# A change to a kernel

A Trainium2 kernel in raw Bass. Each change is traced through the code before it is run; then its result is given, and at the end why.

## The inputs

From the reference program:

~~~python
D_MODEL = 1024
BATCH = 1
SEQ = 512
DEPTH = 1
CHUNK = 64
Q_BLOCK = 128
N_HEADS = 8
HEAD_DIM = 64
ATTN_WIDTH = N_HEADS * 2 * HEAD_DIM
POOL_WINDOWS = (2, 4, 8, 16)
POOL_GROUP = 128
N_POOL_GROUPS = len(POOL_WINDOWS)
POOL_WIDTH = N_POOL_GROUPS * POOL_GROUP
IN_WIDTH = 3 * ATTN_WIDTH + POOL_WIDTH
N_BRANCHES = 2
N_BUCKETS = 32
MAX_DISTANCE = 128
MEM_LEN = 256
X_HEADS = 4
X_HEAD_DIM = D_MODEL // X_HEADS
N_EXPERTS = 32
TOP_K = 4
D_FF = D_MODEL
SWIGLU_ALPHA = 1.702
SWIGLU_LIMIT = 7.0
MOE_BLOCK = 128
EPS = 1e-6
kernel_name = "hybrid_diffattn_pool_moe_chunk_causal"
_drawn_inputs = setup_inputs
def setup_inputs(seed: int = 0) -> dict:
    key = jax.random.key(seed)
    ks = iter(jax.random.split(key, 40))
    L = DEPTH
    f32 = jnp.float32
    def nrm(shape, scale):
        return jax.random.normal(next(ks), shape, f32) * scale
    def gain(shape):
        return 1.0 + nrm(shape, 0.05)
    return {
        "x": nrm((BATCH, SEQ, D_MODEL), 1.0),
        "mem": nrm((BATCH, MEM_LEN, D_MODEL), 1.0),
        "norm_mix_g": gain((L, D_MODEL)),
        "w_in": nrm((L, D_MODEL, IN_WIDTH), D_MODEL ** -0.5),
        "lambda_q1": nrm((L, HEAD_DIM), 0.1),
        "lambda_k1": nrm((L, HEAD_DIM), 0.1),
        "lambda_q2": nrm((L, HEAD_DIM), 0.1),
        "lambda_k2": nrm((L, HEAD_DIM), 0.1),
        "rel_bias": nrm((N_BUCKETS, N_HEADS), 0.5),
        "subln_g": gain((L, 2 * HEAD_DIM)),
        "w_attn_up": nrm((L, ATTN_WIDTH, D_MODEL), ATTN_WIDTH ** -0.5),
        "pool_mix": nrm((L, N_POOL_GROUPS, POOL_GROUP, POOL_GROUP), POOL_GROUP ** -0.5),
        "pool_scale": 1.0 + nrm((L, POOL_WIDTH), 0.1),
        "w_pool_up": nrm((L, POOL_WIDTH, D_MODEL), POOL_WIDTH ** -0.5),
        "w_gate": nrm((L, D_MODEL, N_BRANCHES * D_MODEL), D_MODEL ** -0.5),
        "b_gate": nrm((L, N_BRANCHES * D_MODEL), 0.1),
        "w_out": nrm((L, D_MODEL, D_MODEL), D_MODEL ** -0.5),
        "norm_x_g": gain((L, D_MODEL)),
        "norm_mem_g": gain((L, D_MODEL)),
        "w_xq": nrm((L, D_MODEL, D_MODEL), D_MODEL ** -0.5),
        "w_xkv": nrm((L, D_MODEL, 2 * D_MODEL), D_MODEL ** -0.5),
        "w_xo": nrm((L, D_MODEL, D_MODEL), D_MODEL ** -0.5),
        "norm_ffn_g": gain((L, D_MODEL)),
        "w_router": nrm((L, D_MODEL, N_EXPERTS), D_MODEL ** -0.5),
        "b_router": nrm((L, N_EXPERTS), 0.01),
        "w_gu": nrm((L, N_EXPERTS, D_MODEL, 2 * D_FF), D_MODEL ** -0.5),
        "b_gu": nrm((L, N_EXPERTS, 2 * D_FF), 0.01),
        "w_down": nrm((L, N_EXPERTS, D_FF, D_MODEL), D_FF ** -0.5),
        "b_down": nrm((L, N_EXPERTS, D_MODEL), 0.01),
        "final_norm_g": gain((D_MODEL,)),
    }
def setup_inputs(seed=0):
    import zlib
    import numpy as np
    out = dict(_drawn_inputs(seed))
    spreads = {}
    factors = {'norm_x_g': 4.396, 'b_gu': 8.0, 'b_down': 8.0}
    for name, (base, spread) in spreads.items():
        noise = np.random.default_rng([zlib.crc32(name.encode()), seed]).standard_normal(out[name].shape)
        drawn = base * np.exp(spread * noise) if base else spread * noise
        out[name] = __import__('jax').numpy.asarray(drawn.astype(out[name].dtype))
    for name, factor in factors.items():
        out[name] = (out[name] * factor).astype(out[name].dtype)
    return out
~~~

## The kernel

This version passes the check below. Parts that the changes do not touch are left out, as marked.

~~~python
import math
from contextlib import ExitStack
import concourse.bass as bass
from concourse import mybir
from concourse.alu_op_type import AluOpType as ALU
F32 = mybir.dt.float32
F32R = mybir.dt.float32r
BF16 = mybir.dt.bfloat16
I32 = mybir.dt.int32
U32 = mybir.dt.uint32
ACT = mybir.ActivationFunctionType
AX = mybir.AxisListType
P = 128
D = 1024
KT = D // P
T = 512
TT = T // P
# ... lines 18 to 20 left out
PAD = 16
# ... lines 22 to 24 left out
E = 32
TOPK = 4
CAP = 96
EXTRA = T * TOPK // CAP
BLOCKS = E + EXTRA + 1
# ... lines 30 to 35 left out
RING = 4
# ... lines 37 to 64 left out
CHUNKS, DENSE_UNITS = plan_chunks()
# ... lines 66 to 74 left out
    runs = []
# ... lines 76 to 84 left out
    at = 0
# ... lines 86 to 90 left out
def build(nc, A, out):
    with ExitStack() as ctx:
        def at(name, kb, shape, dt=F32):
            return nc.alloc_sbuf_tensor_at(name, shape, dt, offset=SB0 + int(kb * KB))
# ... lines 95 to 103 left out
        def sem(name):
            return ctx.enter_context(nc.semaphore(name))
# ... lines 106 to 129 left out
        X = at("X", 160, [P, TT, D])
# ... lines 131 to 145 left out
        zeros = at("zeros", 200, [P, D])
        junk_mem = at("junk_mem", 200, [P, D])
        junk_x = at("junk_x", 200, [P, D])
        qxT = at("qxT", 176, [P, KT, T])
        pT = at("pT", 192, [P, 2, 2, T])
# ... lines 151 to 161 left out
        sig = at("sig", 112, [CAP, D])
        lin = at("lin", 116, [CAP, D])
        hid = at("hid", 120, [CAP, D])
# ... lines 165 to 171 stand in the diff
        ones = small("ones", [P, P], BF16)
        lower = small("lower", [P, P], BF16)
        vecT = small("vecT", [P, 53])
# ... lines 175 to 189 left out
            late[0] += (size + 31) // 32 * 32
            return nc.alloc_sbuf_tensor_at(name, shape, dt, offset=SB0 + here)
        sel_gu = at("sel_gu", 182, [3 * E, CAP], BF16)
# ... lines 193 to 203 stand in the diff
        top8 = later("top8", [P, TT, 8])
        topi = later("topi", [P, TT, 8], U32)
        topif = later("topif", [P, TT, TOPK])
        hot = later("hot", [P, TT, TOPK, E])
# ... lines 208 to 212 left out
        base = later("base", [P, E])
        chosenb = later("chosenb", [P, TT, E], BF16)
        nth = later("nth", [P, TT, E])
        logitT = at("logitT", 202, [E, T])
        assert late[0] <= 204 * KB
        late[0] = 192 * KB
        picked = later("picked", [P, TT, TOPK, E])
        destf = later("destf", [P, TT * TOPK])
# ... lines 221 to 227 stand in the diff
        iota_s = at("iota_s", 150, [P, CAP])
        first_sel = at("first_sel", 140, [P, 2, TT, CAP])
        brt = at("brt", 149, [P, E])
        esum = at("esum", 149.25, [P, 2, TT])
        biasrep = at("biasrep", 152, [P, HEADS, RELW])
        vecs = at("vecs", 144, [53, P])
        lamrow = at("lamrow", 145, [P, 4, HD])
        lamjunk = at("lamjunk", 146.5, [P, 2, HD])
        relrow = at("relrow", 147, [P, E, HEADS])
# ... lines 237 to 245 stand in the diff
        act_emptied, dve_emptied = sem("act_emptied"), sem("dve_emptied")
        x_in = [sem(f"x_in{t}") for t in range(TT)]
        vecs_in, lam_in, rel_in, first_in, poolw_in, mem_in, x_again, wr_in = (
            sem(n) for n in ("vecs_in", "lam_in", "rel_in", "first_in", "poolw_in", "mem_in", "x_again", "wr_in"))
        gains_in, braw_in = sem("gains_in"), sem("braw_in")
        const_step, const_ready = sem("const_step"), sem("const_ready")
        chain = sem("chain")
        vec_ps, vec_ready = sem("vec_ps"), sem("vec_ready")
        sq_done, norm_ready, turned, turn_hi, turn_lo = (
            sem(n) for n in ("sq_done", "norm_ready", "turned", "turn_hi", "turn_lo"))
        lam_dots, lam_exp = sem("lam_dots"), sem("lam_exp")
        biasrep_ready, biasrep_out = sem("biasrep_ready"), sem("biasrep_out")
        bias_in, bias_masked = sem("bias_in"), sem("bias_masked")
        pool_ready, pool_ps, mix_ready, mix_hi, mix_lo = (
            sem(n) for n in ("pool_ready", "pool_ps", "mix_ready", "mix_hi", "mix_lo"))
        logits_ps, z_ready, neg_ready, exp_ready, w_ready, wT_ps, wT_ready, av_ps, av_read, asq_ready = (
            sem(n) for n in ("logits_ps", "z_ready", "neg_ready", "exp_ready", "w_ready", "wT_ps", "wT_ready",
                             "av_ps", "av_read", "asq_ready"))
        a_normed, aT_ps, aT_hi, aT_lo = (sem(n) for n in ("a_normed", "aT_ps", "aT_hi", "aT_lo"))
        merged_f, merged_h, merged_l = sem("merged_f"), sem("merged_h"), sem("merged_l")
        xl_ps, xneg, xexp, xp_ready, xpT_ps, xpT_ready, xo_ps, xo_hi, xo_lo = (
            sem(n) for n in ("xl_ps", "xneg", "xexp", "xp_ready", "xpT_ps", "xpT_ready", "xo_ps", "xo_hi", "xo_lo"))
        bias3_ready, hf_ready, hf_stored, hfT_ps, hfT_ready = (
            sem(n) for n in ("bias3_ready", "hf_ready", "hf_stored", "hfT_ps", "hfT_ready"))
        rl_ps, top_sub, top_exp, chosen_ready, rank_ps, count_ps, dest_ready, ctl_ready = (
            sem(n) for n in ("rl_ps", "top_sub", "top_exp", "chosen_ready", "rank_ps", "count_ps", "dest_ready",
                             "ctl_ready"))
        table_zeroed, table_filled, table_in = sem("table_zeroed"), sem("table_filled"), sem("table_in")
        late_const = sem("late_const")
        out_first, xo_first = sem("out_first"), sem("xo_first")
        rlT_ps, rlT_ready = sem("rlT_ps"), sem("rlT_ready")
        first_sel_ready, first_ps, first_ready = sem("first_sel_ready"), sem("first_ps"), sem("first_ready")
        zeros_ready = sem("zeros_ready")
        idx_copied, gathered, x_turned, x_hi, x_ready = (
            sem(n) for n in ("idx_copied", "gathered", "x_turned", "x_hi", "x_ready"))
        sel_gu_ready, sel_dn_ready, gu_biased, dn_biased = (
            sem(n) for n in ("sel_gu_ready", "sel_dn_ready", "gu_biased", "dn_biased"))
# ... lines 283 to 289 stand in the diff
        NORM_X, NORM_MEM, NORM_HX, NORM_FFN, NORM_OUT = range(5)
        SQ_BEFORE = {NORM_X: 0, NORM_MEM: TT, NORM_HX: TT + 2, NORM_FFN: 2 * TT + 2}
        W = {"q": (A["w_in"][0], 0), "k": (A["w_in"][0], D), "v": (A["w_in"][0], 2 * D), "u": (A["w_in"][0], 3 * D),
# ... lines 293 to 296 left out
        MAIN, TAIL = DENSE_UNITS - 4, DENSE_UNITS
# ... lines 298 to 304 left out
        def _(sp):
            for t in range(TT):
                sp.dma_start(x_raw[:, t, :], A["x"][0, t * P:(t + 1) * P, :]).then_inc(x_in[t], 16)
            sp.wait_ge(vecs_in, 16 * len(VEC_ROWS))
            def dense_unit(u):
                ch, half = UNITS[u]
                w, col = W[ch.name]
                if u >= RING:
                    sp.wait_ge(lo_done, u - RING + 1)
                src = w[half * 512:half * 512 + 512, col + ch.c * 512:col + ch.c * 512 + 512]
                dst = raw[:, u % RING, :].rearrange("p (k n) -> p k n", k=4)
                sp.dma_start(dst, src.rearrange("(k p) n -> p k n", p=P)).then_inc(raw_landed[u % RING], 16)
            for u in range(DENSE_UNITS):
                dense_unit(u)
            def gate_up_unit(e, k, m, lo_value=None):
                src = A["w_gu"][0][bass.ds(e, 1), k * P:(k + 1) * P, :].rearrange("a p n -> p (a n)")
                if lo_value is not None:
                    sp.wait_ge(lo_done, lo_value)
                sp.dma_start(raws[m % RAWS], src).then_inc(raw_landed[m % RAWS], 16)
            def down_unit(e, j, m, lo_value):
                src = A["w_down"][0][bass.ds(e, 1), 2 * j * P:(2 * j + 2) * P, :].rearrange(
                    "a (k p) n -> p (a k) n", p=P)
                sp.wait_ge(lo_done, lo_value)
# ... lines 328 to 331 left out
            sp.wait_ge(bias3_ready, 1)
# ... lines 333 to 336 left out
            with sp.Fori(1, E) as i:
                for k in range(KT):
                    gate_up_unit(i, k, k + 8, 12 * i + MAIN + k - RAWS + 1)
                for j in range(4):
                    down_unit(i - 1, j, j + 16, 12 * i + MAIN + 8 + j - RAWS + 1)
            for j in range(4):
                down_unit(E - 1, j, j + 8, 12 * E + MAIN + j - RAWS + 1)
            sp.wait_ge(ctl_ready, 1)
            n_over = sp.value_load(ctl[0:1, EXTRA:EXTRA + 1], min_val=0, max_val=EXTRA)
            with sp.If(n_over > 0):
                with sp.Fori(0, n_over) as n:
                    e = sp.value_load(ctl[0:1, bass.ds(n, 1)], min_val=0, max_val=E - 1)
                    for k in range(KT):
# ... lines 350 to 355 stand in the diff
            sp.wait_ge(out_stored, 16 * TT)
        @block.gpsimd
        def _(pool):
            g = nc.gpsimd
            g.memset(ones[:, :], 1.0).then_inc(const_step, 1)
            g.memset(ident[:, :], 0.0).then_inc(const_step, 1)
            pool.wait_ge(const_step, 2)
            g.affine_select(out=ident[:, :], in_=ident[:, :], compare_op=ALU.not_equal, fill=1.0, base=0,
                            pattern=[[-1, P]], channel_multiplier=1).then_inc(const_ready, 1)
            g.affine_select(out=lower[:, :], in_=ones[:, :], compare_op=ALU.is_gt, fill=0.0, base=0,
                            pattern=[[1, P]], channel_multiplier=-1).then_inc(const_ready, 1)
            pool.dma_start(relrow[:, :, :].rearrange("p b h -> p (b h)"), A["rel_bias"].rearrange(
                "(a b) h -> a (b h)", a=1).broadcast_to([P, E * HEADS])).then_inc(rel_in, 16)
            for n, name in enumerate(("lambda_q1", "lambda_k1", "lambda_q2", "lambda_k2")):
                pool.dma_start(lamrow[:, n, :], A[name][0:1, :].broadcast_to([P, HD])).then_inc(lam_in, 16)
            pool.dma_start(first16[:, :, :].rearrange("p g t -> p (g t)"), A["first_means"].broadcast_to([P, 4 * PAD])
# ... lines 372 to 382 left out
            for h in range(HEADS):
                if h >= 2:
                    pool.wait_ge(z_ready, 2 * TT * (h - 1))
                src = bass.AP(tensor=bias_rows.tensor, offset=h * P * RELW + P - 1, ap=[[RELW - 1, P], [1, T]])
                pool.dma_start(relbias[:, h % 2, :], src).then_inc(bias_in, 16)
                pool.wait_ge(bias_in, 16 * (h + 1))
                g.memset(relbias[0:CHUNK, h % 2, T - CHUNK:T], NEG).then_inc(bias_masked, 1)
            pool.wait_ge(av_ps, STEPS)
            g.memset(zeros[:, :], 0.0).then_inc(zeros_ready, 1)
# ... lines 392 to 396 left out
            pool.dma_start(X[:, :, :], A["x"][0].rearrange("(t p) d -> p t d", p=P)).then_inc(x_again, 16)
# ... lines 398 to 402 left out
            pool.dma_start(gain_ffn[:, :], A["norm_ffn_g"][0:1, :].broadcast_to([P, D])).then_inc(gains_in, 16)
            pool.dma_start(gain_out[:, :], A["final_norm_g"].rearrange("(a d) -> a d", a=1).broadcast_to([P, D])
# ... lines 405 to 418 stand in the diff
                   allow_small_or_imprecise_dtypes=True).then_inc(late_const, 1)
            g.memset(pick[:, :], 1.0).then_inc(const_step, 1)
            for n in range(3):
                pool.wait_ge(const_step, 4 + n)
# ... lines 423 to 433 stand in the diff
                                     in_offset=bass.IndirectOffsetOnAxis(ap=idx_cur[:, :], axis=0)
                                     ).then_inc(gathered, 16)
            def select(sel, e, ready, biased=None, used=None):
                pool.wait_ge(const_step, 7)
# ... lines 438 to 443 stand in the diff
                                     in_offset=bass.IndirectOffsetOnAxis(ap=first_idx[:, e:e + 1], axis=0)
                                     ).then_inc(gathered, 16)
            select(sel_gu, 0, sel_gu_ready)
            select(sel_dn, 0, sel_dn_ready)
            pool.wait_ge(hf_stored, 16 * TT)
            gather_first(0)
            pool.wait_ge(x_turned, 1)
# ... lines 451 to 470 stand in the diff
                with pool.Fori(E, n_over + E) as n:
                    e = pool.value_load(ctl[0:1, bass.ds(n - E, 1)], min_val=0, max_val=E - 1)
# ... lines 473 to 485 stand in the diff
            prepared = [0]
            def prep(u):
# ... lines 488 to 490 left out
                s.activation(whi[:, u % RING, :], raw[:, u % RING, :], ACT.Copy).then_inc(hi_done, 1)
# ... lines 492 to 500 left out
            def turn_evac(turn, base, hi, gcol):
                for k in range(KT):
                    act.wait_ge(turned, KT * turn + k + 1)
                    s.activation(hi[:, k, :], ps[:, (base + k) % 8, :], ACT.Copy, scale=vecT[:, gcol + k:gcol + k + 1]
                                 ).then_inc(turn_hi, 1)
            def read_chunk(ch, tile, last=4, extra=None, held_back=0):
# ... lines 507 to 509 left out
                for i in range(last):
                    ins = tile(i, ps[:, ch.bank + i, :])
                ins.then_inc(act_emptied, 1)
# ... lines 513 to 537 left out
            for it in range(STEPS + 4):
# ... lines 539 to 546 left out
                if 0 <= st < STEPS:
# ... lines 548 to 551 left out
                    s.activation(wtsT[:, st % 2, 0:kb, :], ps[:, 4 + st % 2, 0:kb * P].rearrange(
                        "p (k q) -> p k q", k=kb), ACT.Copy).then_inc(wT_ready, 1)
# ... lines 554 to 559 left out
                    s.activation(asq[:, :], qa[:, h, qt * P:(qt + 1) * P], ACT.Square,
                                 accum_out=ssa[:, TT * h + qt:TT * h + qt + 1]).then_inc(asq_ready, 1)
            for h in range(HEADS):
# ... lines 563 to 570 stand in the diff
            bg = vec_column("b_gate")
            for ch in OF["g0"]:
                read_chunk(ch, lambda i, b: s.activation(
                    branch[:, 4 * ch.c + i, :], b, ACT.Sigmoid, bias=vecT[:, bg + 4 * ch.c + i:bg + 4 * ch.c + i + 1]))
            for ch in OF["ya"]:
# ... lines 576 to 582 stand in the diff
                    gate1[:, 4 * ch.c + i, :], b, ACT.Sigmoid,
                    bias=vecT[:, bg + 8 + 4 * ch.c + i:bg + 8 + 4 * ch.c + i + 1]))
            gate1_evac(OF["g1"][0])
            mg = vec_column("norm_mem_g")
            for k in range(KT):
                act.wait_ge(turned, KT + k // 2 * 2 + 2)
                s.activation(mThi[:, k, :], ps[:, OF["mt"][0].bank + k // 2, k % 2 * MEM:(k % 2 + 1) * MEM], ACT.Copy,
                             scale=vecT[:, mg + k:mg + k + 1]).then_inc(turn_hi, 1)
# ... lines 591 to 594 left out
            for k in range(KT):
                act.wait_ge(merged_f, k + 1)
                s.activation(mergedhi[:, k, :], branch[:, k, :], ACT.Copy).then_inc(merged_h, 1)
            for ch in OF["xk"]:
                read_chunk(ch, lambda i, b: s.activation(kxT[:, 4 * ch.c + i, :], b[:, 0:MEM], ACT.Copy),
                           extra=(merged_l, KT))
            for ch in OF["xv"]:
                read_chunk(ch, lambda i, b: s.activation(vx[:, i, ch.c * 512:ch.c * 512 + 512], b, ACT.Copy), last=2)
# ... lines 603 to 612 left out
            def cross_out(h):
                for j in range(2):
                    act.wait_ge(xo_ps, 2 * h + j + 1)
                    s.activation(oThi[:, 2 * h + j, :], ps[:, 4 + j, :], ACT.Copy).then_inc(xo_hi, 1)
            for it in range(XH * TT + 1):
# ... lines 618 to 622 left out
                if 0 <= st < XH * TT:
# ... lines 624 to 627 left out
                    s.activation(pT[:, h % 2, :, qt * P:(qt + 1) * P], ps[:, 2 + st % 2, 0:MEM].rearrange(
                        "p (k q) -> p k q", k=2), ACT.Copy).then_inc(xpT_ready, 1)
# ... lines 630 to 639 left out
            for t in range(TT):
                act.wait_ge(hf_ready, t + 1)
                act.dma_start(hf_rows[t * P:(t + 1) * P, :], hf_tile[t]).then_inc(hf_stored, 16)
            for k in range(KT):
                act.wait_ge(hfT_ps, k + 1)
                s.activation(hfT[:, k, :], ps[:, (OF["xo"][0].bank + k) % 8, :], ACT.Copy).then_inc(hfT_ready, 1)
            act.wait_ge(rlT_ps, 1)
            s.activation(logitT[:, :], ps[0:E, OF["xo"][0].bank, :], ACT.Copy).then_inc(rlT_ready, 1)
            prep_to(DENSE_UNITS + RING)
            act.wait_ge(top_sub, 1)
            s.activation(gatew[:, :], gatew[:, :], ACT.Exp).then_inc(top_exp, 1)
            def hi(m, raw_value, used_value):
                act.wait_ge(raw_landed[m % RAWS], raw_value)
                act.wait_ge(unit_used, used_value)
                s.activation(whi[:, m % RING, :], raws[m % RAWS], ACT.Copy).then_inc(hi_done, 1)
            def gate(i1):
                act.wait_ge(glu_ready, i1)
                s.activation(sig[:, :], glu[:, :], ACT.Sigmoid, scale=ALPHA).then_inc(sig_ready, 1)
            def x_part(i1):
                act.wait_ge(x_turned, i1)
                s.activation(xhi[:, :, :], ps[:, 6:8, :].rearrange("p b (k n) -> p (b k) n", n=P)[:, :, 0:CAP], ACT.Copy
                             ).then_inc(x_hi, 1)
            def a_part(i1):
# ... lines 663 to 675 stand in the diff
                if j == 11:
                    gate(1)
                    x_part(2)
                hi(j, moe_landed(j), U + j - RING + 1)
            def block(i, last=False):
                for j in range(4, 12):
                    if j == 7:
                        a_part(i + 0)
                    hi(j + 8, 32 * i + (moe_landed(j + 8) - 32), 12 * i + (MAIN + j - RING + 1))
                gate(i + 1)
                x_part(i + 2)
                for j in range(12, 16):
# ... lines 688 to 699 stand in the diff
                with act.Fori(0, n_over) as n:
                    for j in range(8):
                        hi(j, 32 * n + moe_landed(12 * E + j), 12 * n + (TAIL + 12 * E + j - RING + 1))
                    gate(n + (E + 1))
                    x_part(n + (E + 2))
# ... lines 705 to 713 stand in the diff
                    act.wait_ge(sq_done, 3 * TT + 2 + t)
                s.activation(junk_out[:, :], X[:, t, :], ACT.Square, accum_out=stat[:, NORM_OUT, t:t + 1]
                             ).then_inc(sq_done, 1)
        @block.vector
        def _(dve):
# ... lines 719 to 721 left out
            def link(ins):
                links[0] += 1
                ins.then_inc(chain, 1)
                dve.wait_ge(chain, links[0])
# ... lines 726 to 742 left out
            def norm(which, tiles, dst, src):
                dve.wait_ge(sq_done, SQ_BEFORE[which] + tiles[-1] + 1)
                rstd(stat[:, which, tiles[0]:tiles[-1] + 1], D)
                for t in tiles:
                    v_.tensor_scalar(dst(t), src(t), stat[:, which, t:t + 1], None, ALU.mult).then_inc(norm_ready, 1)
# ... lines 748 to 756 left out
            v_.tensor_scalar(gsub, vecT[:, sub:sub + 1], 1.0 - LAM_INIT, None, ALU.mult).then_inc(vec_ready, 1)
# ... lines 758 to 763 left out
            for n in range(2):
                ins = v_.tensor_tensor_reduce(lamjunk[:, n, :], lamrow[:, 2 * n, :], lamrow[:, 2 * n + 1, :], 1.0, 0.0,
                                              ALU.mult, ALU.add, lam4[:, n:n + 1])
            ins.then_inc(lam_dots, 1)
# ... lines 768 to 770 left out
            for i in range(3):
                ins = v_.memset(padded[i][:, 0:PAD], 0.0)
# ... lines 773 to 777 left out
            for g, w in enumerate(WINDOWS):
                cur, spare = 0, [1, 2]
                ins = v_.tensor_copy(padded[0][:, PAD:], ps[:, ch.bank + g, :])
                if g == len(WINDOWS) - 1:
                    ins.then_inc(dve_emptied, 1)
# ... lines 783 to 801 left out
            for g in range(4):
                dve.wait_ge(pool_ps, g + 1)
                v_.tensor_scalar(mixT[:, g, :], ps[:, OF["pm"][0].bank + g, :], vecT[:, pcol + g:pcol + g + 1], None,
                                 ALU.mult).then_inc(mix_ready, 1)
            dve.wait_ge(mix_ready, 4)
            v_.memset(newton[:, 0, 0:1], 0.0).then_inc(dve_emptied, 1)
            for it in range(STEPS + 3):
                if it < STEPS:
# ... lines 810 to 813 left out
                    for m in range(2):
                        v_.tensor_tensor_reduce(zexp[:, b, m, 0:n], ps[:, 2 * b + m, 0:n], relbias[:, h % 2, T - n:T],
                                                1.0, -3e38, ALU.add, ALU.max, att[:, b, m:m + 1]).then_inc(z_ready, 1)
                    dve.wait_ge(z_ready, 2 * it + 2)
                    v_.tensor_scalar(att[:, b, 2:4], att[:, b, 0:2], -1.0, None, ALU.mult).then_inc(neg_ready, 1)
                st = it - 1
                if 0 <= st < STEPS:
# ... lines 821 to 827 left out
                    v_.scalar_tensor_tensor(out=wts[:, b, 0:n], in0=zexp[:, b, 0, 0:n], scalar=att[:, b, 6:7],
                                            in1=zexp[:, b, 1, 0:n], op0=ALU.mult, op1=ALU.add).then_inc(w_ready, 1)
# ... lines 830 to 837 left out
            for h in range(HEADS):
                o = qa[:, h, :].rearrange("p (q d) -> p q d", q=TT)
                v_.tensor_tensor(o, o, ssa[:, h * TT:(h + 1) * TT].unsqueeze(2).broadcast_to([P, TT, P]),
                                 ALU.mult).then_inc(a_normed, 1)
# ... lines 842 to 851 left out
            for ch in OF["ya"]:
                dve.wait_ge(act_emptied, OF["g0"][ch.c].emptied)
                dve.wait_ge(unit_used, ch.end_unit)
                for i in range(4):
                    c = branch[:, 4 * ch.c + i, :]
                    ins = v_.tensor_tensor(c, ps[:, ch.bank + i, :], c, ALU.mult)
                ins.then_inc(dve_emptied, 1)
# ... lines 859 to 863 left out
            for k in range(KT):
                dve.wait_ge(turn_hi, KT + k // 2 * 2 + 2)
                ins = v_.scalar_tensor_tensor(
                    out=mTlo[:, k, :], in0=ps[:, OF["mt"][0].bank + k // 2, k % 2 * MEM:(k % 2 + 1) * MEM],
                    scalar=vecT[:, mg + k:mg + k + 1], in1=mThi[:, k, :].bitcast(F32), op0=ALU.mult, op1=ALU.subtract)
            ins.then_inc(dve_emptied, 1)
            prep_to(OF["g1"][-1].end_unit + RING)
            for ch in OF["yb"]:
                dve.wait_ge(act_emptied, OF["g1"][ch.c].emptied)
                dve.wait_ge(unit_used, ch.end_unit)
                for i in range(4):
                    c = gate1[:, 4 * ch.c + i, :]
                    ins = v_.tensor_tensor(c, ps[:, ch.bank + i, :], c, ALU.mult)
                ins.then_inc(dve_emptied, 1)
                dve.wait_ge(dve_emptied, ch.emptied)
                prep_to(ch.end_unit + RING)
                for i in range(4):
                    k = 4 * ch.c + i
                    v_.tensor_tensor(branch[:, k, :], branch[:, k, :], gate1[:, k, :], ALU.add).then_inc(merged_f, 1)
# ... lines 883 to 888 left out
            def residual(half, ch, first_done, count):
# ... lines 890 to 893 left out
                for i in range(2):
                    x = X[:, 2 * half + i, :]
                    ins = v_.tensor_tensor(x, ps[:, ch.bank + 2 * i:ch.bank + 2 * i + 2, :].rearrange(
                        "p b n -> p (b n)"), x, ALU.add)
                ins.then_inc(dve_emptied, 1)
# ... lines 899 to 910 left out
            for it in range(XH * TT + 1):
# ... lines 912 to 916 left out
                if 0 <= st < XH * TT:
                    dve.wait_ge(xexp, st + 1)
                    link(v_.reciprocal(xst[:, st % 4, 2:3], xst[:, st % 4, 1:2]))
                    v_.tensor_scalar(ex[:, st % 4, :], ex[:, st % 4, :], xst[:, st % 4, 2:3], None,
                                     ALU.mult).then_inc(xp_ready, 1)
# ... lines 922 to 934 left out
            for half in range(2):
# ... lines 936 to 938 left out
                for t in (2 * half, 2 * half + 1):
                    v_.scalar_tensor_tensor(out=hf_tile[t], in0=X[:, t, :], scalar=stat[:, NORM_FFN, t:t + 1],
                                            in1=gain_ffn[:, :], op0=ALU.mult, op1=ALU.mult).then_inc(hf_ready, 1)
# ... lines 942 to 948 left out
            def x_part(i1):
                dve.wait_ge(x_hi, i1)
                v_.tensor_tensor(xlo[:, :, :], ps[:, 6:8, :].rearrange("p b (k n) -> p (b k) n", n=P)[:, :, 0:CAP],
                                 xhi[:, :, :].bitcast(F32), ALU.subtract).then_inc(x_ready, 1)
            def a_part(i1):
                dve.wait_ge(a_hi, i1)
                v_.tensor_tensor(alo[:, :, :], ps[:, 6:8, :].rearrange("p b (k n) -> p (b k) n", n=P)[:, :, 0:CAP],
                                 ahi[:, :, :].bitcast(F32), ALU.subtract).then_inc(a_ready, 1)
            def gate(i1, used_value):
                dve.wait_ge(unit_used, used_value)
# ... lines 959 to 962 left out
                dve.wait_ge(glu_ready, i1)
                dve.wait_ge(gu_read, i1)
                v_.scalar_tensor_tensor(out=lin[:, :], in0=lin[:, :], scalar=1.0, in1=glu[:, :], op0=ALU.add,
                                        op1=ALU.mult).then_inc(t_ready, 1)
                dve.wait_ge(t_ready, i1)
                dve.wait_ge(sig_ready, i1)
                v_.tensor_tensor(hid[:, :], lin[:, :], sig[:, :], ALU.mult).then_inc(hid_ready, 1)
            dve.wait_ge(rl_ps, 1)
            link(v_.tensor_tensor(logit[:, :, :], ps[:, OF["xo"][0].bank + 1, 0:TT * E].rearrange("p (t e) -> p t e", t=TT),
                                  brt[:, :].unsqueeze(1).broadcast_to([P, TT, E]), ALU.add))
            for t in range(TT):
                ins = v_.max(top8[:, t, :], logit[:, t, :])
            link(ins)
            for t in range(TT):
                ins = v_.max_index(topi[:, t, :], top8[:, t, :], logit[:, t, :])
            link(ins)
            gw = gatew[:, :].rearrange("p (t k) -> p t k", t=TT)
# ... lines 980 to 986 stand in the diff
                                      [P, TT * TOPK, E]), ALU.is_equal))
            link(v_.tensor_reduce(chosen[:, :, :], hot[:, :, :, :].rearrange("p t k e -> p t e k"), AX.X, ALU.add
# ... lines 989 to 993 left out
            for e in range(2):
                for t in range(TT):
                    v_.tensor_scalar(first_sel[:, e, t, :], iota_s[:, :], rank[:, t, e:e + 1], chosen[:, t, e:e + 1],
                                     ALU.is_equal, ALU.mult).then_inc(first_sel_ready, 1)
# ... lines 998 to 1004 left out
            own = base
# ... lines 1006 to 1021 left out
            for j in range(3, (T - 1) // CAP + 1):
                link(v_.scalar_tensor_tensor(out=nth[:, :, :], in0=rank[:, :, :], scalar=float(j * CAP),
                                             in1=nth[:, :, :], op0=ALU.is_ge, op1=ALU.add))
            link(v_.tensor_tensor(nth[:, :, :], nth[:, :, :], over[:, :, :], ALU.add))
            link(v_.tensor_tensor(over[:, :, :], over[:, :, :], base[:, :].unsqueeze(1).broadcast_to([P, TT, E]),
                                  ALU.mult))
            link(v_.tensor_tensor(over[:, :, :], over[:, :, :], iota_e[:, :].unsqueeze(1).broadcast_to([P, TT, E]),
                                  ALU.add))
            link(v_.scalar_tensor_tensor(out=over[:, :, :], in0=nth[:, :, :], scalar=float(1 - CAP * BLOCKS),
                                         in1=over[:, :, :], op0=ALU.mult, op1=ALU.add))
            link(v_.scalar_tensor_tensor(out=rank[:, :, :], in0=rank[:, :, :], scalar=float(BLOCKS),
                                         in1=over[:, :, :], op0=ALU.mult, op1=ALU.add))
            for t in range(TT):
                ins = v_.tensor_tensor(picked[:, t, :, :], hot[:, t, :, :],
                                       rank[:, t, :].unsqueeze(1).broadcast_to([P, TOPK, E]), ALU.mult)
            link(ins)
            link(v_.tensor_reduce(destf[:, :], picked[:, :, :, :].rearrange("p t k e -> p (t k) e"), AX.X, ALU.add))
            v_.tensor_copy(dest[:, :], destf[:, :]).then_inc(dest_ready, 1)
# ... lines 1040 to 1046 stand in the diff
            link(v_.tensor_scalar(ctlf[:, 0:EXTRA], ctlf[:, 0:EXTRA], float(E - 1), None, ALU.min))
            link(v_.tensor_copy(ctlf[:, EXTRA:EXTRA + 1], upto[:, 16 + E - 1:16 + E]))
            v_.tensor_copy(ctl[0:1, :], ctlf[0:1, :]).then_inc(ctl_ready, 1)
# ... lines 1050 to 1055 left out
            def block(i, last=False):
                for j in range(4, 12):
                    if j == 7:
                        a_part(i + 0)
                    lo(j + 8, 12 * i + (MAIN + j + 1))
                gate(i + 1, 12 * i + (MAIN + 8))
                x_part(i + 2)
                for j in range(12, 16):
                    if last and j == 13:
                        a_part(i + 1)
                    lo(j + 8, 12 * i + (MAIN + j + 1))
            with dve.Fori(1, E - 1) as i:
# ... lines 1068 to 1070 left out
            with dve.If(n_over > 0):
                with dve.Fori(0, n_over) as n:
                    for j in range(8):
                        lo(j, 12 * n + (TAIL + 12 * E + j + 1))
                    gate(n + (E + 1), 12 * n + (TAIL + 12 * E + 8))
                    x_part(n + (E + 2))
                    for j in range(8, 12):
# ... lines 1078 to 1091 stand in the diff
                for tt in (t, t + 1):
                    v_.scalar_tensor_tensor(out=fin[:, tt, :], in0=X[:, tt, :],
                                            scalar=stat[:, NORM_OUT, tt:tt + 1], in1=gain_out[:, :],
                                            op0=ALU.mult, op1=ALU.mult).then_inc(fin_ready, 1)
        @block.tensor
        def _(pe):
            t_ = nc.tensor
            def split_product(dst, first, second, start, stop):
                t_.matmul(dst, first[0], second[0], start=start, stop=False)
                t_.matmul(dst, first[0], second[1], start=False, stop=False)
                return t_.matmul(dst, first[1], second[0], start=False, stop=stop)
# ... lines 1103 to 1106 left out
            def dense(ch, act_hi, act_lo, feature_major, ready=None, n=T, tiles=4):
                free_banks(ch)
                kts = 4 * ch.units
                for half in range(ch.units):
                    u = ch.first_unit + half
                    if ready:
                        pe.wait_ge(ready[0], ready[1][half])
                    pe.wait_ge(lo_done, u + 1)
                    for kk in range(4):
                        k = 4 * half + kk
                        for i in range(tiles):
                            if feature_major:
# ... lines 1119 to 1121 left out
                                dst = ps[:, ch.bank + i, 0:n]
                            else:
# ... lines 1124 to 1126 left out
                                dst = ps[:, ch.bank + i, :]
# ... lines 1128 to 1149 left out
            def turn(base, src, ready, before, done, second=None):
                for pair in range(2):
                    for k0 in (0, KT // 2):
                        if pair == 0 and k0 and second is not None:
                            pe.wait_ge(*second)
                        for t in (2 * pair, 2 * pair + 1):
                            pe.wait_ge(ready, before + t + 1)
# ... lines 1157 to 1163 left out
            t_.transpose(ps[:, 6, 0:53], vecs[:, :], ident[0:53, 0:53]).then_inc(vec_ps, 1)
# ... lines 1165 to 1312 left out
            def turn_x(i1, free=None):
                pe.wait_ge(gathered, 16 * i1)
# ... lines 1315 to 1320 left out
            def turn_a(i1, free):
                pe.wait_ge(hid_ready, i1)
# ... lines 1323 to 1327 left out
            def gate_up(i1, first_lo, free=None, halfway=None):
                pe.wait_ge(sel_gu_ready, i1)
# ... lines 1330 to 1333 left out
                mm.then_inc(gu_biased, 1)
                pe.wait_ge(x_ready, i1)
# ... lines 1336 to 1345 left out
            def down(i1, first_lo, free=None):
                pe.wait_ge(sel_dn_ready, i1)
                if free is not None:
                    pe.wait_ge(y_copied, free)
# ... lines 1350 to 1352 left out
                mm.then_inc(dn_biased, 1)
                pe.wait_ge(a_ready, i1)
# ... lines 1355 to 1402 left out
~~~

## The check

Each version is built for the chip and then run in the instruction-level simulator with its race detector on. The run must end, and the outputs must be finite and agree with the reference within bounds. A version can fail by a data race, a semaphore race, a deadlock, NaN or inf, wrong values, a read of memory that it has not written, or a refusal by the build. The simulator fills memory that was never written with NaN and refuses most reads of bytes that still belong to an earlier tile.

## Change 1, to the kernel above

~~~diff
--- before.py
+++ after.py
@@ -165,7 +165,8 @@
         ahi = at("ahi", 124, [P, KT, CAP], F32R)
         alo = at("alo", 136, [P, KT, CAP], F32R)
         ybuf = at("ybuf", 140, [CAP, D])
-        parts = at("parts", 0, [P, TT * TOPK, D])
+        added = at("added", 0, [P, TT, D])
+        mark = at("mark", 183.0625, [1, 1])
         junk_out = at("junk_out", 96, [P, D])
         fin = at("fin", 112, [P, TT, D])
         ident = small("ident", [P, P])
@@ -193,11 +194,14 @@
         sel_dn = at("sel_dn", 182.25, [3 * E, CAP], BF16)
         pick = at("pick", 182.5, [96, E], BF16)
         idx_cur = at("idx_cur", 182.75, [CAP, 1], I32)
-        slots = at("slots", 183, [CAP, BLOCKS], I32)
+        ycur = at("ycur", 183, [CAP, 2], I32)
+        ygate = at("ygate", 183, [CAP, 2])
+        slots = at("slots", 192, [CAP, BLOCKS, 2], I32)
         dest = at("dest", 183.25, [P, TT * TOPK], I32)
         gatew = at("gatew", 183.375, [P, TT * TOPK])
         ctl = at("ctl", 183.5, [1, EXTRA + 1], I32)
-        tok = at("tok", 183.625, [P, TT], I32)
+        entry = at("entry", 183.875, [P, TT * TOPK, 2], I32)
+        entry_gate = at("entry_gate", 183.875, [P, TT * TOPK, 2])
         tokf = at("tokf", 183.6875, [P, TT])
         first_idx = at("first_idx", 183.75, [CAP, 2], I32)
         logit = later("logit", [P, TT, E])
@@ -221,7 +225,7 @@
         assert late[0] <= 196 * KB
         tail_le = at("tail_le", 144, [P, EXTRA, E])
         ctlf = at("ctlf", 146.75, [P, EXTRA + 1])
-        zero_rows = at("zero_rows", 147.75, [BLOCKS, CAP], I32)
+        empty = at("empty", 150.5, [CAP, BLOCKS, 2], I32)
         iota_e = at("iota_e", 148.25, [P, E])
         over_base = at("over_base", 148.5, [P, E])
         iota_j = at("iota_j", 148.75, [P, EXTRA])
@@ -237,9 +241,9 @@
         first16 = at("first16", 198.5, [P, 4, PAD])
         poolw = at("poolw", 200, [P, 4, P])
         ps = ctx.enter_context(nc.psum_tensor("ps", [P, 8, 512], F32))
-        hf_rows = nc.dram_tensor("hf_rows", [T, D], F32, kind="Internal").ap()
-        slot_table = nc.dram_tensor("slot_table", [CAP * BLOCKS, 1], I32, kind="Internal").ap()
-        y_rows = nc.dram_tensor("y_rows", [CAP * BLOCKS, D], F32, kind="Internal").ap()
+        hf_rows = nc.dram_tensor("hf_rows", [T + CAP, D], F32, kind="Internal").ap()
+        slot_table = nc.dram_tensor("slot_table", [CAP * BLOCKS, 2], I32, kind="Internal").ap()
+        moe_rows = nc.dram_tensor("moe_rows", [T + CAP, D], F32, kind="Internal").ap()
         bias_rows = nc.dram_tensor("bias_rows", [HEADS, P, RELW], F32, kind="Internal").ap()
         raw_landed = [sem(f"raw_landed{i}") for i in range(RAWS)]
         hi_done, lo_done, unit_used = sem("hi_done"), sem("lo_done"), sem("unit_used")
@@ -283,7 +287,8 @@
         glu_ready, gu_read, sig_ready, t_ready, hid_ready, a_turned, a_hi, a_ready = (
             sem(n) for n in ("glu_ready", "gu_read", "sig_ready", "t_ready", "hid_ready", "a_turned",
                              "a_hi", "a_ready"))
-        y_copied, y_stored, moe_done = sem("y_copied"), sem("y_stored"), sem("moe_done")
+        rows_zeroed, ycur_ready, gate_ready = sem("rows_zeroed"), sem("ycur_ready"), sem("gate_ready")
+        y_copied, y_added, moe_done = sem("y_copied"), sem("y_added"), sem("moe_done")
         part_in = [sem(f"part_in{t}") for t in range(TT)]
         fin_sq, fin_ready, out_stored = sem("fin_sq"), sem("fin_ready"), sem("out_stored")
         block = ctx.enter_context(nc.Block())
@@ -350,6 +355,9 @@
                         gate_up_unit(e, k, k, 12 * n + (TAIL + 12 * E + k - RAWS + 1))
                     for j in range(4):
                         down_unit(e, j, j + 8, 12 * n + (TAIL + 12 * E + 8 + j - RAWS + 1))
+            sp.wait_ge(moe_done, 1)
+            for t in range(TT):
+                sp.dma_start(added[:, t, :], moe_rows[t * P:(t + 1) * P, :]).then_inc(part_in[t], 16)
             for t in range(TT):
                 sp.wait_ge(fin_ready, t + 1)
                 sp.dma_start(out[0, t * P:(t + 1) * P, :], fin[:, t, :]).then_inc(out_stored, 16)
@@ -405,14 +413,17 @@
                            ).then_inc(gains_in, 16)
             pool.wait_ge(bias3_ready, 1)
             pool.dma_start(brt[:, :], A["b_router"][0:1, :].broadcast_to([P, E])).then_inc(gains_in, 16)
-            g.memset(zero_rows[:, :], 0).then_inc(const_step, 1)
+            g.memset(mark[:, :], 0.0)
+            g.memset(empty[:, :, 1], 0).then_inc(const_step, 1)
+            g.iota(empty[:, :, 0], [[0, BLOCKS]], base=T, channel_multiplier=1).then_inc(late_const, 1)
             g.iota(iota_e[:, :], [[1, E]], base=0, channel_multiplier=0,
                    allow_small_or_imprecise_dtypes=True).then_inc(late_const, 1)
             g.iota(over_base[:, :], [[-1, E]], base=E - 1, channel_multiplier=0,
                    allow_small_or_imprecise_dtypes=True).then_inc(late_const, 1)
             g.iota(iota_j[:, :], [[1, EXTRA]], base=0, channel_multiplier=0,
                    allow_small_or_imprecise_dtypes=True).then_inc(late_const, 1)
-            g.iota(tok[:, :], [[P, TT]], base=0, channel_multiplier=1).then_inc(late_const, 1)
+            g.iota(entry[:, :, 0].rearrange("p (t k) -> p t k", t=TT), [[P, TT], [0, TOPK]], base=0, channel_multiplier=1
+                   ).then_inc(late_const, 1)
             g.iota(tokf[:, :], [[P, TT]], base=0, channel_multiplier=1,
                    allow_small_or_imprecise_dtypes=True).then_inc(late_const, 1)
             g.iota(iota_s[:, :], [[1, CAP]], base=0, channel_multiplier=0,
@@ -423,11 +434,14 @@
                 g.affine_select(out=pick[E * n:E * n + E, :], in_=pick[E * n:E * n + E, :], compare_op=ALU.is_equal,
                                 fill=0.0, base=0, pattern=[[-1, E]], channel_multiplier=1).then_inc(const_step, 1)
             pool.wait_ge(const_step, 7)
-            pool.dma_start(slot_table.rearrange("(b s) a -> b (s a)", s=CAP), zero_rows[:, :]).then_inc(table_zeroed, 16)
+            pool.wait_ge(late_const, 7)
+            pool.dma_start(slot_table.rearrange("(s b) a -> s (b a)", b=BLOCKS), empty[:, :, :].rearrange("s b a -> s (b a)")
+                           ).then_inc(table_zeroed, 16)
             def gather(block_column, copied, turned_before):
                 pool.wait_ge(table_in, 16)
                 pool.wait_ge(x_turned, turned_before)
-                g.tensor_copy(idx_cur[:, :], slots[:, bass.ds(block_column, 1)]).then_inc(idx_copied, 1)
+                g.tensor_copy(idx_cur[:, :], slots[:, bass.ds(block_column, 1), 0]).then_inc(idx_copied, 1)
+                pool.wait_ge(rows_zeroed, 16 * (TT + 2))
                 pool.wait_ge(hf_stored, 16 * TT)
                 pool.wait_ge(idx_copied, copied)
                 g.indirect_dma_start(out=xg[:, :], out_offset=None, in_=hf_rows,
@@ -438,6 +452,17 @@
                 if used is not None:
                     pool.wait_ge(biased, used)
                 g.tensor_copy(sel[:, :], pick[:, bass.ds(e, 1)].broadcast_to([3 * E, CAP])).then_inc(ready, 1)
+            def add_rows(block_column, ready, before=None):
+                if before is not None:
+                    pool.wait_ge(y_added, before)
+                g.tensor_copy(ycur[:, :], slots[:, bass.ds(block_column, 1), :].rearrange("s b a -> s (b a)")
+                              ).then_inc(ycur_ready, 1)
+                pool.wait_ge(rows_zeroed, 16 * (TT + 2))
+                pool.wait_ge(y_copied, ready)
+                pool.wait_ge(ycur_ready, ready)
+                g.tensor_tensor(mark[:, :], mark[:, :], mark[:, :], ALU.max)
+                g.indirect_dma_start(out=moe_rows, out_offset=bass.IndirectOffsetOnAxis(ap=ycur[:, 0:1], axis=0),
+                                     in_=ybuf[:, :], in_offset=None, compute_op=ALU.add).then_inc(y_added, 16)
             def gather_first(e):
                 pool.wait_ge(first_ready, e + 1)
                 g.indirect_dma_start(out=xg[:, :], out_offset=None, in_=hf_rows,
@@ -451,20 +476,28 @@
             gather_first(1)
             select(sel_gu, 1, sel_gu_ready, gu_biased, 1)
             pool.wait_ge(table_zeroed, 16)
-            pool.wait_ge(late_const, 6)
             pool.wait_ge(dest_ready, 1)
+            pool.wait_ge(gate_ready, 1)
             for n in range(TT * TOPK):
                 g.indirect_dma_start(
                     out=slot_table, out_offset=bass.IndirectOffsetOnAxis(ap=dest[:, n:n + 1], axis=0),
-                    in_=tok[:, n // TOPK:n // TOPK + 1], in_offset=None).then_inc(table_filled, 16)
+                    in_=entry[:, n, :], in_offset=None).then_inc(table_filled, 16)
             pool.wait_ge(table_filled, 16 * TT * TOPK)
-            pool.dma_start(slots[:, :], slot_table.rearrange("(s b) a -> s (b a)", b=BLOCKS)).then_inc(table_in, 16)
+            pool.dma_start(slots[:, :, :].rearrange("s b a -> s (b a)"), slot_table.rearrange("(s b) a -> s (b a)", b=BLOCKS)
+                           ).then_inc(table_in, 16)
             gather(2, 1, 2)
             select(sel_dn, 1, sel_dn_ready, dn_biased, 1)
-            with pool.Fori(2, E) as i:
+            select(sel_gu, 2, sel_gu_ready, gu_biased, 2)
+            gather(3, 2, 3)
+            add_rows(0, 1)
+            select(sel_dn, 2, sel_dn_ready, dn_biased, 2)
+            with pool.Fori(3, E) as i:
                 select(sel_gu, i, sel_gu_ready, gu_biased, i + 0)
                 gather(i + 1, i, i + 1)
+                add_rows(i - 2, i - 1, 16 * i - 32)
                 select(sel_dn, i, sel_dn_ready, dn_biased, i + 0)
+            add_rows(E - 2, E - 1, 16 * (E - 2))
+            add_rows(E - 1, E, 16 * (E - 1))
             pool.wait_ge(ctl_ready, 1)
             n_over = pool.value_load(ctl[0:1, EXTRA:EXTRA + 1], min_val=0, max_val=EXTRA)
             with pool.If(n_over > 0):
@@ -473,13 +506,10 @@
                     select(sel_gu, e, sel_gu_ready, gu_biased, n + 0)
                     select(sel_dn, e, sel_dn_ready, dn_biased, n + 0)
                     gather(n + 1, n, n + 1)
-            pool.wait_ge(moe_done, 1)
-            for t in range(TT):
-                for k in range(TOPK):
-                    n = t * TOPK + k
-                    g.indirect_dma_start(out=parts[:, n, :], out_offset=None, in_=y_rows,
-                                         in_offset=bass.IndirectOffsetOnAxis(ap=dest[:, n:n + 1], axis=0)
-                                         ).then_inc(part_in[t], 16)
+                    add_rows(n, n + 1, 16 * n)
+                    pool.wait_ge(y_added, 16 * n + 16)
+            pool.wait_ge(y_added, 16 * E)
+            g.memset(mark[:, :], 0.0).then_inc(moe_done, 1)
         @block.scalar
         def _(act):
             s = nc.scalar
@@ -563,8 +593,10 @@
                 act.wait_ge(aT_ps, h + 1)
                 s.activation(aThi[:, h, :], ps[:, (OF["g0"][0].bank + h) % 8, :], ACT.Copy, scale=gsub).then_inc(aT_hi, 1)
             act.wait_ge(zeros_ready, 1)
-            act.dma_start(y_rows.rearrange("(s b) d -> s b d", b=BLOCKS)[:, E:, :],
-                          zeros[0:CAP, :].unsqueeze(1).broadcast_to([CAP, BLOCKS - E, D])).then_inc(y_stored, 16)
+            for t in range(TT):
+                act.dma_start(moe_rows[t * P:(t + 1) * P, :], zeros[:, :]).then_inc(rows_zeroed, 16)
+            act.dma_start(moe_rows[T:, :], zeros[0:CAP, :]).then_inc(rows_zeroed, 16)
+            act.dma_start(hf_rows[T:, :], zeros[0:CAP, :]).then_inc(rows_zeroed, 16)
             for i in range(4):
                 s.activation(mixhi[:, i, :], mixT[:, i, :], ACT.Copy).then_inc(mix_hi, 1)
             prep_to(OF["v"][-1].end_unit + RING)
@@ -576,7 +608,7 @@
                 act.wait_ge(dve_emptied, ch.emptied)
                 prep_to(ch.end_unit + RING)
             act.wait_ge(mem_in, 16 * (MEM // P))
-            act.wait_ge(y_stored, 16)
+            act.wait_ge(rows_zeroed, 16 * (TT + 2))
             squares(NORM_MEM, range(MEM // P), lambda t: mem_raw[:, t, :], junk_mem[:, :])
             def gate1_evac(ch):
                 read_chunk(ch, lambda i, b: s.activation(
@@ -663,13 +695,11 @@
                 act.wait_ge(a_turned, i1)
                 s.activation(ahi[:, :, :], ps[:, 6:8, :].rearrange("p b (k n) -> p (b k) n", n=P)[:, :, 0:CAP], ACT.Copy
                              ).then_inc(a_hi, 1)
-            def store(i0, i1, used_value, stored_value):
-                act.wait_ge(y_stored, stored_value)
+            def weigh(i1, used_value):
+                act.wait_ge(ycur_ready, i1)
                 act.wait_ge(unit_used, used_value)
-                s.activation(ybuf[:, :], ps[0:CAP, 4:6, :].rearrange("p b n -> p (b n)"), ACT.Copy).then_inc(y_copied, 1)
-                dst = y_rows.rearrange("(s b) d -> s b d", b=BLOCKS)[:, bass.ds(i0, 1), :].rearrange("s a d -> s (a d)")
-                act.wait_ge(y_copied, i1)
-                act.dma_start(dst, ybuf[:, :]).then_inc(y_stored, 16)
+                s.activation(ybuf[:, :], ps[0:CAP, 4:6, :].rearrange("p b n -> p (b n)"), ACT.Copy, scale=ygate[:, 1:2]
+                             ).then_inc(y_copied, 1)
             U = DENSE_UNITS
             x_part(1)
             for j in range(4, 12):
@@ -688,12 +718,11 @@
                     if last and j == 13:
                         a_part(i + 1)
                     hi(j + 8, 32 * i + (moe_landed(j + 8) - 32), 12 * i + (MAIN + j - RING + 1))
-                store(i - 1, i + 0, 12 * i + (MAIN + 12), 16 * i)
+                weigh(i + 0, 12 * i + (MAIN + 12))
             with act.Fori(1, E - 1) as i:
                 block(i)
             block(E - 1, last=True)
-            store(E - 1, E, 12 * E + MAIN + 4, 16 * E)
-            act.wait_ge(y_stored, 16 * (E + 1))
+            weigh(E, 12 * E + MAIN + 4)
             act.wait_ge(ctl_ready, 1)
             n_over = act.value_load(ctl[0:1, EXTRA:EXTRA + 1], min_val=0, max_val=EXTRA)
             with act.If(n_over > 0):
@@ -705,9 +734,7 @@
                     for j in range(8, 12):
                         hi(j, 32 * n + moe_landed(12 * E + j), 12 * n + (TAIL + 12 * E + j - RING + 1))
                     a_part(n + (E + 1))
-                    store(n + E, n + (E + 1), 12 * n + (TAIL + 12 * E + 12), 16 * n + 16 * (E + 1))
-                    act.wait_ge(y_stored, 16 * n + 16 * (E + 2))
-            s.activation(junk_out[:, 0:1], ones[:, 0:1], ACT.Copy).then_inc(moe_done, 1)
+                    weigh(n + (E + 1), 12 * n + (TAIL + 12 * E + 12))
             for t in range(TT):
                 act.wait_ge(fin_sq, t + 1)
                 if t > 0:
@@ -980,7 +1007,7 @@
             v_.tensor_tensor(gw, top8[:, :, 0:TOPK], top8[:, :, 0:1].broadcast_to([P, TT, TOPK]),
                              ALU.subtract).then_inc(top_sub, 1)
             link(v_.tensor_copy(topif[:, :, :], topi[:, :, 0:TOPK]))
-            dve.wait_ge(late_const, 6)
+            dve.wait_ge(late_const, 7)
             link(v_.tensor_tensor(hot[:, :, :, :].rearrange("p t k e -> p (t k) e"),
                                   iota_e[:, :].unsqueeze(1).broadcast_to([P, TT * TOPK, E]),
                                   topif[:, :, :].rearrange("p t k -> p (t k)").unsqueeze(2).broadcast_to(
@@ -1040,7 +1067,8 @@
             dve.wait_ge(top_exp, 1)
             link(v_.tensor_reduce(esum[:, 0, :], gw, AX.X, ALU.add))
             link(v_.reciprocal(esum[:, 1, :], esum[:, 0, :]))
-            link(v_.tensor_tensor(gw, gw, esum[:, 1, :].unsqueeze(2).broadcast_to([P, TT, TOPK]), ALU.mult))
+            v_.tensor_tensor(entry_gate[:, :, 1].rearrange("p (t k) -> p t k", t=TT), gw,
+                             esum[:, 1, :].unsqueeze(2).broadcast_to([P, TT, TOPK]), ALU.mult).then_inc(gate_ready, 1)
             link(v_.tensor_tensor(tail_le[:, :, :], upto[:, 16:].unsqueeze(1).broadcast_to([P, EXTRA, E]),
                                   iota_j[:, :].unsqueeze(2).broadcast_to([P, EXTRA, E]), ALU.is_le))
             link(v_.tensor_reduce(ctlf[:, 0:EXTRA], tail_le[:, :, :], AX.X, ALU.add))
@@ -1078,14 +1106,8 @@
                         lo(j, 12 * n + (TAIL + 12 * E + j + 1))
                     a_part(n + (E + 1))
             for t in range(TT):
-                dve.wait_ge(part_in[t], 16 * TOPK)
-                for k in range(TOPK):
-                    n = t * TOPK + k
-                    ins = v_.scalar_tensor_tensor(out=X[:, t, :], in0=parts[:, n, :], scalar=gatew[:, n:n + 1],
-                                                  in1=X[:, t, :], op0=ALU.mult, op1=ALU.add)
-                    if k < TOPK - 1:
-                        link(ins)
-                ins.then_inc(fin_sq, 1)
+                dve.wait_ge(part_in[t], 16)
+                v_.tensor_tensor(X[:, t, :], X[:, t, :], added[:, t, :], ALU.add).then_inc(fin_sq, 1)
             for t in range(0, TT, 2):
                 dve.wait_ge(sq_done, 3 * TT + 2 + t + 2)
                 rstd(stat[:, NORM_OUT, t:t + 2], D)
~~~

### Trace

1. The hunks, in diff order.
- `parts` becomes `added` (0 KiB, 16 KiB long). New `mark` is [1,1] at 183.0625.
- `ycur`/`ygate` share 183. `slots` moves to 192 with pairs, and `entry`/`entry_gate` sit at 183.875.
- `zero_rows` becomes `empty` at 150.5.
- `hf_rows` and `moe_rows` have T+CAP rows. `slot_table` is two words wide.
- Semaphores `rows_zeroed`, `ycur_ready`, `gate_ready` and `y_added` are added, and `y_stored` goes.
- SP loads `added` after `moe_done`.
- Pool gets new constants, `late_const` 7, `add_rows`, a peeled loop and a final memset of `mark`.
- ACT zeroes DRAM rows, and `weigh` replaces `store`.
- DVE writes gates to `entry_gate` and does a single add per tile.

2. Placement. EXTRA = 2048//96 = 21 and BLOCKS = 54. `slots` and `empty` take 54*2*4 = 432 bytes. `iota_s` ends at 150.375, so `empty` (150.5 to 150.92) is clear of it and of `biasrep` at 152. `entry` takes 128 bytes and ends at exactly 184. `first_idx` ends at 183.758. `ycur` takes 8 bytes, and `mark` begins 64 bytes after its start. `slots` overlays `picked`; the table load follows `dest_ready`, which follows the linked reduce that reads `picked`. Owners in left-out lines cannot be checked.

3. Constants. `const_step` is 2, then `empty` 3, `pick` 4, and 5, 6, 7 from the selects. `late_const` counts empty, iota_e, over_base, iota_j, entry, tokf and iota_s, which is 7. Both printed waits ask for 7. Closed.

4. Do padding slots go out of range or repeat an index? `base=T, channel_multiplier=1` gives 512+s, at most 607, inside 608 rows. Within one block each s differs, and a token picks an expert once. The DMA page of the Trainium skill demands unique indices within an accumulating scatter, and they are unique. The padding gate is integer 0, hence 0.0. `first_idx` may hold token 0 for padding of experts 0 and 1, but `weigh` multiplies those rows by 0. `dest` = rank*54 + block matches `"(s b) a"` on both the zeroing and the load.

5. Zeroing. TT + 2 = 6 DMAs give 96 = `16 * (TT + 2)`. `gather_first` has no such wait, so is the tail of `hf_rows` unordered with it? ACT waits 96 before the memory norm and issues the `hf_stored` DMAs later; `pool.wait_ge(hf_stored, 16 * TT)` carries the order. `zeros` is memset on all 128 partitions.

6. Gates. DVE waits for `late_const` 7, writes the odd words, then increments `gate_ready`; Pool waits for it before the scatters. The next DVE link reads `upto` and writes `tail_le`, so dropping the link is harmless. Does the int32 `tensor_copy` of gate bits lose precision? The GPSIMD page says the ordinary path computes in fp32. If this copy took that path, bit patterns near 2^30 would lose about six low mantissa bits, roughly 4e-6 relative: small at worst.

7. Handshake of `add_rows` and `weigh`. First: `ycur` copied (ready 1), `weigh(1)` waits for it and for unit_used MAIN+24, y_copied becomes 1, then the DMA. At i=3: `add_rows(1, 2, 16)`. At i=16: (14, 15, 224). At i=31: (29, 30, 464). Then (30, 31, 480) and (31, 32, 496). Each copy waits for the previous accumulate, protecting `ycur`; `weigh` waits for that copy, protecting `ybuf`. Accumulates never overlap.

8. Deadlock? At `add_rows(0, 1)` Pool has already issued select gu 2 and gather 3. `weigh(1)` needs down of expert 0, with sel_dn_ready 1, and x_turned 3, on which gather 3 already waited. At i=3, weigh(2) needs sel_dn_ready 2, set by `select(sel_dn, 1...)`. At i=31, y_copied 30 needs sel_dn_ready 30, also set earlier. Gather 32 makes `gathered` 33*16 before `add_rows(30)`, so x_part(33) runs. Overflow n=32: gather(33,32,33), then add_rows(32,33,512), then a wait for 528. No cycle in the printed lines.

9. `mark`, same-engine accesses. The opening `g.memset(mark[:, :], 0.0)` has no increment, but waits on later Pool instructions (`const_step` 7) come before its first use. Between two `g.tensor_tensor(mark...)` stands the `ycur` copy with `pool.wait_ge(ycur_ready, ready)`; that copy is later on the Pool queue than the earlier `tensor_tensor`, so it covers it.

10. Is the final write `g.memset(mark[:, :], 0.0).then_inc(moe_done, 1)` covered the same way? With no overflow the preceding Pool instructions are `g.tensor_tensor(mark...)`, which has no increment, the indirect DMA, the ctl wait and load, and `pool.wait_ge(y_added, 16 * E)`. `y_added` is raised by the DMA, and no Pool compute instruction after the last `tensor_tensor` is waited on. This code elsewhere does not let DMA issue stand for completion of earlier compute: `pool.wait_ge(idx_copied, copied)` and the removed `act.wait_ge(y_copied, i1)` stand before DMAs. It also orders plain same-engine rewrites: ACT waits on its own `sq_done` before rewriting `junk_out`. The GPSIMD page states that Pool completion does not hold back the next Pool instruction. The read and write of `mark` by `tensor_tensor` and the write by `memset` therefore have no semaphore between them. On silicon both touch partition 0, hence one core, and the values are all 0, so only a race report could come of it. The overflow path ends the same way.

11. Tail. `added` is loaded after `moe_done`; all accumulates have completed, hence every `weigh` and the units before it. `part_in` reaches 16, matching one DMA per tile. `fin_sq` still rises once per tile. Closed.

12. Weighing. Values, indices, counts and the new cross-engine handshake all close. The one opening is the last rewrite of `mark` in step 10, met on every schedule if the detector holds same-engine rewrites to a completion wait, as the guarded `junk_out` suggests. Whether it credits a DMA issued from Pool with the `tensor_tensor` before it is the doubt. The forecast is a narrow lean to a reported race on `mark`.

Verdict before the run: it fails with a data race (chance of passing: 47 in 100).

### Result

The version was refused by the build.

~~~text
AssertionError: tensor_tensor on nc.gpsimd: max with in0 dt.float32, in1 dt.float32 and out dt.float32 has no Pool-engine datapath: with a floating-point out the Pool engine runs only pow, or add, subtract and mult on floating-point inputs (neuron-cc: NCC_IBIR766 "the Pool engine only supports pow/add/subtract/mult for float TensorTensor", or NCC_IXCG966 / NCC_IXCG083 when in0 is a 32- or 64-bit integer); use nc.vector.tensor_tensor
  line 1422, in kernel: build(nc, handles, out)
  line 365, in build: @block.gpsimd
  line 492, in _: add_rows(0, 1)
  line 463, in add_rows: g.tensor_tensor(mark[:, :], mark[:, :], mark[:, :], ALU.max)
~~~

## Trying a fix

The message refuses a `tensor_tensor` on `nc.gpsimd`: `max` with `dt.float32` inputs and output has no Pool datapath; only pow, add, subtract and mult are allowed there. Its trace leads from `add_rows(0, 1)` to the added line `g.tensor_tensor(mark[:, :], mark[:, :], mark[:, :], ALU.max)`. It is the only Pool `tensor_tensor` printed. Trace steps 9 and 10 consider the ordering of this instruction, not whether Pool supports it. The repair has to leave no unsupported operation while the waits for `rows_zeroed`, `y_copied` and `ycur_ready` still precede the accumulating DMA. Those are waits of their own, and the result in `mark` feeds nothing. Substituting `ALU.add` would build, but would keep an uncounted access before the last memset; removing the line cures the refusal and leaves none.

~~~diff
--- before.py
+++ after.py
@@ -461,5 +461,4 @@
                 pool.wait_ge(y_copied, ready)
                 pool.wait_ge(ycur_ready, ready)
-                g.tensor_tensor(mark[:, :], mark[:, :], mark[:, :], ALU.max)
                 g.indirect_dma_start(out=moe_rows, out_offset=bass.IndirectOffsetOnAxis(ap=ycur[:, 0:1], axis=0),
                                      in_=ybuf[:, :], in_offset=None, compute_op=ALU.add).then_inc(y_added, 16)
~~~

The refused instruction is gone, and the three waits still hold back each indirect DMA. `mark` keeps its opening memset and its last one, with the `const_step` waits between them, so the opening described in step 10 goes too. No semaphore count changes. The remaining risk is a fault that the refusal hid: a likely conflict with a left-out owner of the moved tiles, a dynamic access to `slots`, or a race around the accumulates. The printed handshakes close, which favours a pass. Chance of passing: 75 in 100.

The patched version read memory that it had not written, or went out of bounds.

~~~text
RuntimeError: Attempt to read data for sbuf tensor entry_139 (id: 96) accessed memory that's potentially conflicting with
  - entry_gate_140 (line 94, 
~~~

### A second try, on top of the first

The first fault is gone: the refused operation no longer stands in the build, and the run now reaches a fault that it hid. The message says that a read of sbuf tensor `entry_139` touched memory that conflicts with `entry_gate_140`; it is cut after "(line 94, ". Change 1 places `entry` and `entry_gate` as two tensors at 183.875. Pool's iota writes the even words through `entry`, DVE writes the odd words through `entry_gate`, and the scatter into `slot_table` then reads both words through `entry`. The odd words belong to the other tensor. The semaphores order these accesses, yet the ownership stays split. `ycur` and `ygate` at 183 repeat the slip: Pool writes the first and `weigh` reads the second. A repair has to give each pair one owner; a `bitcast(F32)` view keeps bytes, places and uses.

~~~diff
--- before.py
+++ after.py
@@ -196,5 +196,5 @@
         idx_cur = at("idx_cur", 182.75, [CAP, 1], I32)
         ycur = at("ycur", 183, [CAP, 2], I32)
-        ygate = at("ygate", 183, [CAP, 2])
+        ygate = ycur[:, :].bitcast(F32)
         slots = at("slots", 192, [CAP, BLOCKS, 2], I32)
         dest = at("dest", 183.25, [P, TT * TOPK], I32)
@@ -202,5 +202,5 @@
         ctl = at("ctl", 183.5, [1, EXTRA + 1], I32)
         entry = at("entry", 183.875, [P, TT * TOPK, 2], I32)
-        entry_gate = at("entry_gate", 183.875, [P, TT * TOPK, 2])
+        entry_gate = entry[:, :, :].bitcast(F32)
         tokf = at("tokf", 183.6875, [P, TT])
         first_idx = at("first_idx", 183.75, [CAP, 2], I32)
~~~

Both words of each entry now belong to `entry`, and the copied pair belongs to `ycur`, so the scatter and the scale of `weigh` read their own tensors. Views of equal width change no address or count, and the kernel already uses `bitcast(F32)` on slices. The risks are that a further slice of such a view is refused, that a left-out owner overlaps `slots` or `empty`, or that a race in the accumulates now shows. The closed handshakes favour a pass. Chance of passing: 77 in 100.

The patched version passed the check.

The run confirms that the patched version passes in the simulator; it was not run on a chip. Removing the `ALU.max` line cures the refusal and gives up the dummy instruction before each accumulate. The two `bitcast(F32)` views keep every byte, place and wait, and mend only ownership; no run tested the `ygate` hunk alone. The second patch therefore leaves the same accesses in the same order as the first try: it satisfies the simulator's ownership check and removes no fault that a chip would meet. That a version with `ALU.add` "would build" was not run in these tries.

## Why change 1 failed

The build's rule decides the first fault: a `tensor_tensor` on Pool with a float result may be only pow, or add, subtract or mult on float inputs, and max is not among them. `mark` takes the default `dt=F32`, and `add_rows` is traced while the program is built, so no address, count or wait plays a part. Before the change no printed Pool line was a `tensor_tensor`.

The refusal hid a second fault, which the first try's run showed. The simulator refuses most reads of bytes that are not the reading tensor's own; bytes last written through another tensor at the same place count as the other's, however well the semaphores order the two. Before the change `tok` and `slots` were plain int32 tensors, and the gates stayed in `gatew`, so none of these values was written through one tensor and read through another. A view made by `bitcast` belongs to the tensor that it views.

On a chip. The build refuses this version, so no program exists and nothing reaches a chip.

The trace in hindsight. Step 9 visited the deciding line but asked only about its ordering; that float32 max is available on Pool was assumed without a word. The GPSIMD page of the Trainium skill advises VectorE for elementwise add, mul and max alike, so that advice does not separate max from add; the build's message does.

Steps 10 and 12 built the forecast on a missing wait before `g.memset(mark[:, :], 0.0).then_inc(moe_done, 1)`. The missing wait is real in the print, but no simulator report of it exists: the build stopped the failing version first, and the patched version no longer has the `tensor_tensor`.

Step 1 noted that `ycur`/`ygate` share 183 and that `entry` and `entry_gate` sit at 183.875, and step 6 checked the order of the gate write. Neither asked whether a read through one tensor may take bytes written through the other. Step 12 is therefore wrong to call the last rewrite of `mark` the one opening: the refused operation and the split ownership were two more, and the forecast of a data race named the wrong kind of failure.

Step 6 let the int32 copy of gate bits go as at most a small rounding. The patched version keeps that copy and passes the value check in the simulator.

To carry over. When a change adds an arithmetic instruction on Pool, even a dummy one, check the operation together with the dtypes of inputs and output against what that engine runs, before its ordering. When bytes written under one name are to be read under another, make the second name a view of the same tensor (a `bitcast` where the dtype differs), not a second tensor at the same place.
